# A change to a kernel

A Trainium2 kernel in Tile. Each change is traced through the code before it is run; then its result is given, and at the end why.

## The inputs

From the reference program:

~~~python
D_MODEL = 1024
BATCH = 1
SEQ = 256
DEPTH = 2
CTX_LEN = 256
GRID_W = 64
EPS = 1e-6
ROPE_BASE = 10000.0
Q_BLOCK = 128
MLA_HEADS = 8
MLA_Q_RANK = 384
MLA_KV_RANK = 256
MLA_NOPE = 64
MLA_ROPE = 32
MLA_V = 64
MLA_SCALE = (MLA_NOPE + MLA_ROPE) ** -0.5
GLA_HEADS = 4
GLA_DK = 64
GLA_DV = 128
GLA_GATE_RANK = 16
GLA_GATE_TAU = 16.0
GLA_CHUNK = 64
GLA_QK_W = GLA_HEADS * GLA_DK
GLA_V_W = GLA_HEADS * GLA_DV
NA_HEADS = 8
NA_HEAD_DIM = 64
NA_KH = 8
NA_KW = 16
NA_W = NA_HEADS * NA_HEAD_DIM
NA_SCALE = NA_HEAD_DIM ** -0.5
FFN_HIDDEN = ((8 * D_MODEL + 3 * 256 - 1) // (3 * 256)) * 256
N_BRANCH = 3
MLA_OUT_W = MLA_HEADS * MLA_V
A_SPLITS = (MLA_Q_RANK, MLA_KV_RANK, MLA_ROPE)
B_SPLITS = (GLA_QK_W, GLA_QK_W, GLA_V_W, GLA_V_W, GLA_GATE_RANK, GLA_GATE_RANK)
C_SPLITS = (NA_W, NA_W, NA_W)
GROUP_SPLITS = (sum(A_SPLITS), sum(B_SPLITS), sum(C_SPLITS), N_BRANCH * D_MODEL)
IN_WIDTH = sum(GROUP_SPLITS)
kernel_name = "hybrid_mla_gla_natten_adaln_trunk"
~~~

The reference program's inputs, by name, type and shape:

~~~text
x: float32 [1, 256, 1024]
c: float32 [1, 1024]
ctx: float32 [1, 256, 1024]
c_ctx: float32 [1024]
w_mod: float32 [2, 1024, 6144]
b_mod: float32 [2, 6144]
norm1_w: float32 [2, 1024]
w_in: float32 [2, 1024, 6848]
mla_q_norm_w: float32 [2, 384]
mla_kv_norm_w: float32 [2, 256]
mla_w_q_up: float32 [2, 384, 768]
mla_w_kv_up: float32 [2, 256, 1024]
gla_w_gate_f: float32 [2, 16, 256]
gla_b_gate_f: float32 [2, 256]
gla_w_gate_b: float32 [2, 16, 256]
gla_b_gate_b: float32 [2, 256]
gla_norm_w: float32 [2, 128]
na_rpb: float32 [2, 8, 15, 31]
w_a_o: float32 [2, 512, 1024]
w_b_o: float32 [2, 512, 1024]
w_c_o: float32 [2, 512, 1024]
w_out: float32 [2, 1024, 1024]
norm2_w: float32 [2, 1024]
w_ffn_in: float32 [2, 1024, 5632]
w_ffn_out: float32 [2, 2816, 1024]
final_norm_w: float32 [1024]
~~~

## The kernel

This version passes the check below. Parts that the changes do not touch are left out, as marked.

~~~python
from contextlib import ExitStack
import numpy as np
import concourse.bass as bass
import concourse.tile as tile
from concourse import mybir
from concourse._compat import with_exitstack
F32 = mybir.dt.float32
F32R = mybir.dt.float32r
I32 = mybir.dt.int32
U32 = mybir.dt.uint32
AF = mybir.ActivationFunctionType
ALU = mybir.AluOpType
AX = mybir.AxisListType
L = 2
D = 1024
KD = 8
NT = 512
EPS = 1e-6
MLA_SCALE = 96.0 ** -0.5
HID = 22
CAPS = {"s": 70, "raw": 3, "hi": 3, "lo": 3, "wm": 2, "sm": 24, "b": 8}
HORIZON = {"s": 30000.0, "b": 12000.0, "sm": 20000.0}
SWITCH = 3000.0
EARLY = 4
RAW = 3
FT0 = 6000.0
GROUPS = ((0, 8), (8, 15), (15, 22))
# ... lines 28 to 76 left out
def unit_size(u):
    kind, spec = u
    if kind == "misc":
        return 512
    if kind == "qup":
        return 768
    if kind in ("kup", "vup"):
        return 1024
    return sum(s[2] for s in spec)
class _View:
    def __init__(self, buf, p0, p1, cols, chain, dtype):
        self.buf, self.p0, self.p1, self.cols, self.chain, self.dtype = buf, p0, p1, cols, chain, dtype
    @property
    def shape(self):
        return [self.p1 - self.p0] + list(self.cols.shape)
    def __getitem__(self, idx):
        full = idx if isinstance(idx, tuple) else (idx,)
        p = full[0]
        a, b, _ = p.indices(self.p1 - self.p0)
        cols = self.cols[full[1:]] if len(full) > 1 else self.cols
        return _View(self.buf, self.p0 + a, self.p0 + b, np.asarray(cols), self.chain + (("i", idx),), self.dtype)
    def bitcast(self, dt):
        return _View(self.buf, self.p0, self.p1, self.cols, self.chain + (("b", dt),), dt)
    def rearrange(self, pattern, **kw):
        if pattern == "p a b -> p (a b)":
            cols = self.cols.reshape(-1)
        elif pattern == "p (c s) -> p c s":
            cols = self.cols.reshape(-1, kw["s"])
        else:
            raise ValueError(pattern)
        return _View(self.buf, self.p0, self.p1, cols, self.chain + (("r", pattern, kw),), self.dtype)
    def real(self):
        ap = self.buf.real
        for c in self.chain:
            if c[0] == "i":
                ap = ap[c[1]]
            elif c[0] == "b":
                ap = ap.bitcast(c[1])
            else:
                ap = ap.rearrange(c[1], **c[2])
        return ap
    def region(self):
        c = self.cols
        if self.buf.space == "psum":
            return (0, 128, 0, 1 << 30, None)
        lo, hi = int(c.min()), int(c.max()) + 1
        return (self.p0, self.p1, lo, hi, None if hi - lo == c.size else frozenset(c.reshape(-1).tolist()))
def _meets(a, b):
    if a[1] <= b[0] or b[1] <= a[0] or a[3] <= b[2] or b[3] <= a[2]:
        return False
    if a[4] is None and b[4] is None:
        return True
    sa = a[4] if a[4] is not None else range(a[2], a[3])
    sb = b[4] if b[4] is not None else range(b[2], b[3])
    if a[4] is None:
        return any(x in sa for x in sb)
    return any(x in sb for x in sa) if b[4] is None else not sa.isdisjoint(sb)
class _Buf:
    def __init__(self, tag, shape, dtype, name, space):
        self.tag, self.shape, self.dtype, self.name, self.space = tag, shape, dtype, name, space
        self.reads, self.writes, self.first, self.real, self.slot = [], [], None, None, None
        self.left = 0
        self.used = {}
# ... lines 140 to 142 left out
    def __init__(self, plan, eng):
        self.plan, self.eng = plan, eng
    def __getattr__(self, name):
        return lambda *a, **k: self.plan.record(self.eng, name, a, k)
TABLE = {AF.Exp: 0, AF.Tanh: 0, AF.Ln: 5, AF.Silu: 18}
SEM = {("pe", "pe"): 0.0, ("act", "act"): 130.0, ("dve", "dve"): 125.0, ("act", "dve"): 140.0, ("dve", "act"): 140.0,
       ("pe", "act"): 210.0, ("pe", "dve"): 210.0, ("act", "pe"): 230.0, ("dve", "pe"): 230.0}
class _Plan:
    def __init__(self, caps, horizon):
        self.ops, self.caps, self.horizon = [], caps, horizon
        self.tensor, self.vector, self.scalar, self.sync = (_Engine(self, e) for e in ("pe", "dve", "act", "sp"))
        self.bufs, self.pinned, self.last_pe, self.lead = [], False, None, set()
    def tile(self, tag, shape, dtype, name, space="sbuf"):
        b = _Buf(tag, shape, dtype, name, space)
        self.bufs.append(b)
        n = 1
        for s in shape[1:]:
            n *= s
        return _View(b, 0, shape[0], np.arange(n).reshape(shape[1:]), (), dtype)
    def record(self, eng, name, args, kw):
# ... lines 163 to 178 left out
        w = [v for v in w if isinstance(v, _View)]
        if name == "copy_predicated" or (name == "matmul" and not kw.get("start", True)):
            r.append(w[0])
        deps = set()
# ... lines 183 to 229 left out
    def price(eng, name, w, r, kw):
# ... lines 231 to 244 left out
        if eng == "act":
            c = (50 if psum else 95) + 0.833 * n
            for k in ("bias", "scale"):
                c += 93 if isinstance(kw.get(k), _View) else 0
            return c + (90 if "accum_out" in kw else 0), 0
# ... lines 250 to 256 left out
    def schedule(self):
        ops = self.ops
        n = len(ops)
        for o in ops:
            o.succ, o.ndeps, o.ready, o.end, o.seen = [], len(o.deps), 0.0, None, False
            o.banks = [b for b in o.bufs if b.space == "psum"] if o.eng != "pe" else []
        for o in ops:
# ... lines 264 to 323 left out
        def fits(o, t):
            for b in o.bufs:
                if b.slot is not None:
                    continue
                if b.tag in self.horizon and o.due + lag - t > self.horizon[b.tag]:
                    return False
                have = sum(1 for x in slots[b.tag] if x[2] is None and x[0] <= t)
                rank = 0
# ... lines 332 to 337 left out
                if have <= rank:
                    return False
            return True
        while done < n:
            e = min((x for x in free if cand[x]), key=lambda x: wake.get(x, free[x]))
# ... lines 343 to 426 left out
            if e == "pe":
                o.seen = True
                while pe_at < len(pe_order) and pe_order[pe_at].seen:
                    pe_at += 1
# ... lines 431 to 434 left out
    def emit(self, nc, tc, sb, ps):
        order = self.schedule()
        eng = {"pe": nc.tensor, "dve": nc.vector, "act": nc.scalar, "sp": nc.sync}
        def real(v):
            return v.real() if isinstance(v, _View) else v
        with tc.manual_schedule():
            for o in order:
                for b in o.allocs:
                    pool = ps if b.space == "psum" else sb
                    b.real = pool.tile(b.shape, b.dtype, tag=f"{b.tag}{b.slot[1]}", name=b.name, bufs=1)
                getattr(eng[o.eng], o.name)(*[real(a) for a in o.args], **{k: real(v) for k, v in o.kw.items()})
@with_exitstack
def tile_trunk(ctx: ExitStack, tc: tile.TileContext, xin, wst, wm0, wmt, cbc_in, ct_in, cols_in, fin_in,
               glan_in, gw_in, nab_in, const_in, out):
    nc = _Plan(CAPS, HORIZON)
    def const_tile(shape, dt, tag, name):
        return nc.tile(tag, shape, dt, name)
    def slab(name, dt=F32, shape=None):
        return nc.tile("s", shape or [128, 512], dt, name)
    def wtile(tag, name, dt=F32, shape=None):
        return nc.tile(tag, shape or [128, 1024], dt, name)
    def small(name):
        return nc.tile("sm", [128, 8], F32, name)
    def bank(name, shape=None):
        return nc.tile("b", shape or [128, 512], F32, name, "psum")
    if True:
        units = [layer_units(l) for l in range(L)]
        base = [0, len(units[0])]
        stream = []
        for l in range(L):
            for i, u in enumerate(units[l]):
                stream.append((base[l] + i, unit_size(u)))
                n_out0 = len(u[1]) if u[1] else 0
        def find(l, kind):
            return [i for i, u in enumerate(units[l]) if u[0] == kind]
        seq = []
        outs = find(0, "out")
        last_f2 = find(0, "f2")[-8:]
        for i, u in enumerate(units[0]):
            seq.append((i, unit_size(u)))
            if i == outs[-1]:
                seq += [(j, unit_size(units[0][j])) for j in outs]
            if i == last_f2[-1]:
                seq += [(j, unit_size(units[0][j])) for j in last_f2]
        for i, u in enumerate(units[1]):
            seq.append((base[1] + i, unit_size(u)))
        state = {"pos": 0}
        def take(n_units=1):
            r = []
            for i in range(state["pos"], state["pos"] + n_units):
                idx, n = seq[i]
                raw = wtile("raw", f"raw{i}")
                nc.sync.dma_start(raw[:, :n], wst[idx, :, :n])
                hi = wtile("hi", f"hi{i}", F32R)
                lo = wtile("lo", f"lo{i}", F32R)
                split_to(hi[:, :n], lo[:, :n], raw[:, :n])
                r.append((hi, lo))
            state["pos"] += n_units
            return r if n_units > 1 else r[0]
        const = const_tile([128, 2050], F32, "const", "const")
        ident = const[:, 0:128]
        ones = const[:, 128:256]
        tri = (const[:, 256:384], const[:, 384:512])
        cosT = const[:, 512:768]
        sinT = const[:, 768:1024]
        gmask = (const[:, 1024:1536].bitcast(U32), const[:, 1536:2048].bitcast(U32))
        ct = const_tile([128, 8, 2], F32, "ct", "ct")
        h = []
        for k in range(KD):
            t = slab(f"x{k}")
            nc.sync.dma_start(t, xin[k])
            h.append(t)
        cols = []
        for l in range(L):
            t = const_tile([128, 69], F32, f"cols{l}", f"cols{l}")
            cols.append(t)
        fin = const_tile([128, 8], F32, "fin", "fin")
        cbc = const_tile([128, 2, 1024], F32, "cbc", "cbc")
        zc = const_tile([128, 3], F32, "zc", "zc")
        nc.vector.memset(zc[:, 0:1], 0.0)
        nc.vector.memset(zc[:, 1:2], 1.0)
        zero, one = zc[:, 0:1], zc[:, 1:2]
        warm = slab("warm")
        nc.vector.memset(warm, 0.0)
        wps = bank("warm", [128, 512])
        for _ in range(3):
            nc.tensor.matmul(wps, warm[:, 0:128], warm, start=True, stop=True)
        nc.scalar.activation(zc[:, 2:3], zero, AF.Silu, bias=zero)
        md = [const_tile([128, 2, 48], F32, f"md{l}", f"md{l}") for l in range(L)]
        Acol = [const_tile([128, 2, 16], F32, f"ac{l}", f"ac{l}") for l in range(L)]
        gh = [const_tile([128, 2, 8], F32, f"gh{l}", f"gh{l}") for l in range(L)]
        def mod_finish(l, chunk, vs=(0, 1)):
            s = slice(8 * chunk, 8 * chunk + 8)
            for v in vs:
                nc.vector.tensor_tensor(out=md[l][:, v, s], in0=md[l][:, v, s], in1=cols[l][:, 21 + 8 * chunk : 29 + 8 * chunk], op=ALU.add)
                if chunk in (1, 4):
                    w = 0 if chunk == 1 else 1
                    nc.vector.scalar_tensor_tensor(out=Acol[l][:, v, 8 * w : 8 * w + 8], in0=md[l][:, v, s], scalar=1.0,
                                                   in1=cols[l][:, 8 * w : 8 * w + 8], op0=ALU.add, op1=ALU.mult)
                if chunk == 2:
                    nc.vector.tensor_scalar(out=gh[l][:, v], in0=md[l][:, v, s], scalar1=0.5, scalar2=None, op0=ALU.mult)
        junk = const_tile([128, 1024], mybir.dt.bfloat16, "junk", "junk")
        def mod_jobs(l, chunks, vs):
            jobs = []
            tiles = {}
            def load(m):
                t = wtile("wm", f"wm{l}_{m}")
                nc.sync.dma_start(t, wmt[l, m])
                tiles[m] = t
            ms = [8 * c + i for c in chunks for i in range(8)]
            def job(i):
                def run():
                    if i == 0:
                        load(ms[0])
                    if i + 1 < len(ms):
                        load(ms[i + 1])
                    m = ms[i]
                    t = tiles.pop(m)
                    for v in vs:
                        nc.vector.scalar_tensor_tensor(out=junk, in0=t, scalar=1.0, in1=cbc[:, v], op0=ALU.mult, op1=ALU.mult,
                                                             accum_out=md[l][:, v, m : m + 1])
                    if m % 8 == 7:
                        mod_finish(l, m // 8, vs)
                return run
            return [job(i) for i in range(len(ms))]
        def drive(mains, filler=None, ftotal=1.0, mods=(), head=0.0):
# ... lines 561 to 564 left out
            for _, g in mains:
                for c in g():
                    done += c
                    while filler is not None and fdone < ftotal * (done - head) / (total - head):
# ... lines 569 to 571 left out
                        else:
                            fdone += f
                    nc.pinned = True
                    while mi < nm and mi < nm * done / total:
                        mods[mi]()
                        mi += 1
                    nc.pinned = False
            if filler is not None:
                for _ in filler:
                    pass
            while mi < nm:
                mods[mi]()
                mi += 1
        def gemm(ps, lhs, rhs, ks, width):
            n = len(ks)
            c = 0
            for i, k in enumerate(ks):
                lh, ll = lhs(k)
                rh, rl = rhs(k)
                nc.tensor.matmul(ps, lh, rh, start=(i == 0), stop=False)
                nc.tensor.matmul(ps, lh, rl, start=False, stop=False)
                nc.tensor.matmul(ps, ll, rh, start=False, stop=(i == n - 1))
                c += 3 * max(107, width * 0.42)
                if i % 2 == 1 and i < n - 1:
                    yield c
                    c = 0
            yield c
        def split_to(hi, lo, src):
            nc.scalar.copy(hi, src)
            nc.vector.tensor_tensor(out=lo, in0=src, in1=hi.bitcast(F32), op=ALU.subtract)
        def rsqrt(src, scale, n, name):
            v = small(name + "v")[:, :n]
            a = small(name + "a")[:, :n]
            b = small(name + "b")[:, :n]
            y = small(name + "y")[:, :n]
            nc.vector.tensor_scalar(out=v, in0=src, scalar1=scale, scalar2=EPS, op0=ALU.mult, op1=ALU.add)
            nc.vector.tensor_scalar(out=y.bitcast(I32), in0=v.bitcast(I32), scalar1=-0.5, scalar2=float(0x5F3759DF), op0=ALU.mult, op1=ALU.add)
            for _ in range(3):
                nc.vector.tensor_tensor(out=a, in0=y, in1=y, op=ALU.mult)
                nc.vector.scalar_tensor_tensor(out=b, in0=a, scalar=-0.5, in1=v, op0=ALU.mult, op1=ALU.mult)
                nc.vector.scalar_tensor_tensor(out=y, in0=b, scalar=1.5, in1=y, op0=ALU.add, op1=ALU.mult)
            return y
        def rstd(accs, n, scale, name):
            ps = bank(name + "p", [128, 512])
            for j in range(n // 128):
                for i, a in enumerate(accs):
                    nc.tensor.matmul(ps[:, j : j + 1], a[:, 128 * j : 128 * j + 128], one, start=(i == 0), stop=(i == len(accs) - 1))
            return rsqrt(ps[:, : n // 128], scale, n // 128, name)
        def spread(y, n, name):
            dg = slab(name + "d")
            for j in range(n // 128):
                nc.vector.tensor_scalar(out=dg[:, 128 * j : 128 * j + 128], in0=ident, scalar1=y[:, j : j + 1], scalar2=None, op0=ALU.mult)
            bc = bank(name + "b", [128, 512])
            nc.tensor.matmul(bc[:, :n], ones, dg[:, :n], start=True, stop=True)
            return bc
        def rstd_bc(accs, n, scale, name, res):
            y = rstd(accs, n, scale, name)
            yield 900
            res.append(spread(y, n, name))
            yield 900
        def square_acc(accs, src, i, n, name, apart=True):
            t = slab(name)[:, : src.shape[-1]]
            nc.scalar.activation(t, src, AF.Square, bias=zero)
            if 0 < i < n - 1 or (i == n - 1 and not apart):
                nc.vector.tensor_tensor(out=accs[0], in0=accs[0], in1=t, op=ALU.add)
            else:
                accs.append(t)
        def norm_mod(l, which, v, c0, n, acc, hs, uh, ul, name, res=None):
            res = [] if res is None else res
            yield from rstd_bc(acc, n, 1.0 / D, name, res)
            bc = res[0]
            sh0 = 0 if which == 0 else 24
            for k in range(KD):
                t = slab(f"{name}t{k}")[:, :n]
                hi, lo, sh = uh[k][:, c0 : c0 + n], ul[k][:, c0 : c0 + n], md[l][:, v, sh0 + k : sh0 + k + 1]
                nc.vector.scalar_tensor_tensor(out=t, in0=hs[k][:, c0 : c0 + n], scalar=Acol[l][:, v, 8 * which + k : 8 * which + k + 1],
                                               in1=bc[:, :n], op0=ALU.mult, op1=ALU.mult)
                nc.scalar.activation(hi, t, AF.Identity, bias=sh)
                nc.vector.scalar_tensor_tensor(out=lo, in0=t, scalar=sh, in1=hi.bitcast(F32), op0=ALU.add, op1=ALU.subtract)
            yield 100
        def softmax_items(lat_only, S_fn, V, heads, bias_fn, fin_fn, name):
            items = [(hp, s, q, e) for hp in range(heads // 2) for s in range(1 if lat_only else 2) for q in range(2) for e in range(2)]
            P, PT = {}, {}
            def st_S(it):
                hp, s, q, e = it
                hh = 2 * hp + e
                nk = 512 if s == 0 else 256
                k0 = 0 if s == 0 else 256
                ps = bank(f"{name}s{hh}_{s}_{q}", [128, 512])
                S_fn(ps[:, :nk], hh, 256 * s + 128 * q, k0, nk)
                if s == 0 and bias_fn is not None:
                    bias_fn(ps, hh, q)
                m = small("m")
                nc.vector.tensor_reduce(out=m[:, 1:2], in_=ps[:, :nk], op=ALU.max, axis=AX.X, negate=True)
                p = slab(f"{name}p{hh}_{s}_{q}")
                nc.scalar.activation(p[:, :nk], ps[:, :nk], AF.Exp, bias=m[:, 1:2], accum_out=m[:, 2:3])
# ... lines 668 to 671 left out
            def st_T(it):
                hp, s, q, e = it
                n = 4 if s == 0 else 2
                p = P.pop(it)
                if q == 0:
                    PT[hp, s, e] = [slab(f"{name}pt{hp}_{s}_{e}_{a}", shape=[128, 2, 256]) for a in range(n // 2)]
                ps = bank(f"{name}t{hp}_{s}_{q}_{e}", [128, 4, 128])
                for k in range(n):
                    nc.tensor.transpose(ps[:, k], p[:, 128 * k : 128 * k + 128], ident)
                for a in range(n // 2):
                    nc.scalar.copy(PT[hp, s, e][a][:, :, 128 * q : 128 * q + 128], ps[:, 2 * a : 2 * a + 2])
                return 107 * n
# ... lines 684 to 710 left out
        NF = 5
        wrow, fr, fw, rraw = {}, {}, {}, {}
        homes = ["raw", "raw", "raw", "hi", "hi", "hi", "lo", "lo", "lo", "raw", "raw", "raw", "hi", "hi", "wm", "wm"]
        def load_rows(chunk, m):
            for half in range(2):
                t = wtile(homes.pop(0), f"wmr{chunk}{m}{half}", shape=[128, 4, 256])
                nc.sync.dma_start(t, wm0[chunk, m, half])
                wrow[chunk, m, half] = t
        def load_first(q):
            for p in range(3):
                t = slab(f"fr{p}{q}", shape=[128, 2, 256])
                for i in range(2 * p, min(2 * p + 2, NF)):
                    nc.sync.dma_start(t[:, i % 2], wst[i, :, 256 * q : 256 * q + 256])
                fr[p, q] = t
        def split_first(q):
            for p in range(3):
                n = min(2, NF - 2 * p)
                hi, lo = slab("fh", F32R, [128, 2, 256]), slab("fl", F32R, [128, 2, 256])
                split_to(hi[:, :n], lo[:, :n], fr[p, q][:, :n])
                fw[p, q] = (hi, lo)
        def row_sums(sets):
            ps = bank("mr")
            for i, (chunk, m) in enumerate(sets):
                for half in range(2):
                    w = wrow.pop((chunk, m, half))
                    for j in range(4):
                        nc.tensor.matmul(ps[32 * j : 32 * j + 32, 256 * i : 256 * i + 256], ctp[:, 4 * half + j], w[:, j], start=(half == 0), stop=(half == 1))
            row = slab("mrow")
            nc.scalar.copy(row[:, : 256 * len(sets)], ps[:, : 256 * len(sets)])
            return row
        def row_cols(sets, row):
            pt = bank("mt", [128, 4, 2])
            c = cols[0]
            for i in range(2 * len(sets)):
                nc.tensor.matmul(pt[:, i], row[:, 128 * i : 128 * i + 128], sel, start=True, stop=True)
            for i in range(2 * len(sets)):
                chunk, m = sets[i // 2]
                k = 2 * m + i % 2
                if chunk:
                    nc.vector.tensor_scalar(out=md[0][:, :, 8 + k], in0=pt[:, i], scalar1=c[:, 29 + k : 30 + k], scalar2=None, op0=ALU.add)
                    nc.vector.tensor_scalar(out=Acol[0][:, :, k], in0=md[0][:, :, 8 + k], scalar1=1.0, scalar2=c[:, k : k + 1], op0=ALU.add, op1=ALU.mult)
                else:
                    nc.vector.tensor_scalar(out=shp[:, k, 0:2], in0=pt[:, i], scalar1=c[:, 21 + k : 22 + k], scalar2=None, op0=ALU.add)
        def raw_u(k):
            a, b = slab(f"xh{k}", F32R), slab(f"xl{k}", F32R)
            for v in range(2):
                cv = slice(256 * v, 256 * v + 256)
                nc.scalar.activation(a[:, cv], h[k][:, cv], AF.Identity, bias=zero, scale=Acol[0][:, v, k : k + 1])
                nc.vector.scalar_tensor_tensor(out=b[:, cv], in0=h[k][:, cv], scalar=Acol[0][:, v, k : k + 1], in1=a[:, cv].bitcast(F32),
                                               op0=ALU.mult, op1=ALU.subtract)
            rraw[k] = (a, b)
        uh = [slab(f"uh0_{k}", F32R) for k in range(KD)]
        ul = [slab(f"ul0_{k}", F32R) for k in range(KD)]
        def final_u(k):
            for v in range(2):
                cv, s = slice(256 * v, 256 * v + 256), shp[:, k, v : v + 1]
                t = slab(f"n0t{k}")[:, :256]
                nc.vector.scalar_tensor_tensor(out=t, in0=h[k][:, cv], scalar=Acol[0][:, v, k : k + 1], in1=bcs[:, cv], op0=ALU.mult, op1=ALU.mult)
                nc.scalar.activation(uh[k][:, cv], t, AF.Identity, bias=s)
                nc.vector.scalar_tensor_tensor(out=ul[k][:, cv], in0=t, scalar=s, in1=uh[k][:, cv].bitcast(F32), op0=ALU.add, op1=ALU.subtract)
        nc.pinned = True
        nc.sync.dma_start(ct, ct_in)
        nc.sync.dma_start(const[:, 0:256], const_in[:, 0:256])
        nc.sync.dma_start(cols[0], cols_in[0])
        nc.pinned = False
        load_rows(1, 0)
        load_first(0)
        ctp = slab("ctp", shape=[128, 8, 32])
        nc.vector.memset(ctp, 0.0)
        shp = slab("shp", shape=[128, 8, 32])
        nc.vector.memset(shp, 0.0)
        nc.scalar.activation(ctp[:, :, 0:2], ct, AF.Silu, bias=zero)
        sel = small("sel")[:, 0:2]
        nc.vector.tensor_tensor(out=sel, in0=ident[:, 0:2], in1=ident[:, 32:34], op=ALU.add)
        for i in (64, 96):
            nc.vector.tensor_tensor(out=sel, in0=sel, in1=ident[:, i : i + 2], op=ALU.add)
        for m in range(1, 4):
            load_rows(1, m)
            load_first(m)
        for m in range(4):
            load_rows(0, m)
        def warm_up(n):
            for _ in range(n):
                nc.tensor.matmul(wps, warm[:, 0:128], warm, start=True, stop=True)
        row_cols([(1, 0)], row_sums([(1, 0)]))
        warm_up(2)
        zps = [bank(f"zf{i}") for i in range(NF)]
        plan = {0: [(1, 1)], 2: [(1, 2), (1, 3)], 4: [(0, 0), (0, 1)], 6: [(0, 2), (0, 3)]}
        accs = []
        for k in range(KD):
            square_acc(accs, h[k], k, KD, f"sq0_{k}")
        for k in range(KD):
            if k % 2 == 0:
                split_first(k // 2)
            raw_u(k)
            ws = [[x[:, i % 2, 128 * (k % 2) : 128 * (k % 2) + 128] for x in fw[i // 2, k // 2]] for i in range(NF)]
            for i in range(NF):
                nc.tensor.matmul(zps[i], ws[i][0], rraw[k][0], start=(k == 0), stop=False)
                nc.tensor.matmul(zps[i], ws[i][1], rraw[k][0], start=False, stop=False)
            if k in plan:
                row = row_sums(plan[k])
            if k == 3:
                y = rstd(accs, 512, 1.0 / D, "n0")
            if k == 7:
                pb = [bank("zb"), bank("zb")]
                for p in range(3):
                    n = min(2, NF - 2 * p)
                    o = pb[p // 2][:, 256 * (p % 2) : 256 * (p % 2) + 128 * n]
                    for r in range(2):
                        for j in range(4):
                            kk = 4 * r + j
# ... lines 822 to 826 left out
            for i in range(NF):
                nc.tensor.matmul(zps[i], ws[i][0], rraw[k][1], start=False, stop=(k == KD - 1))
            if k in plan:
                row_cols(plan[k], row)
            if k == 4:
                bc = spread(y, 512, "n0")
                bcs = slab("n0s")
                nc.scalar.copy(bcs, bc)
            if k == 6:
                for kk in range(4):
# ... lines 837 to 840 left out
        for i in range(NF):
            nc.tensor.matmul(pt[:, i], rows[i // 4][:, 128 * (i % 4) : 128 * (i % 4) + 128], sel, start=True, stop=True)
        zb = slab("zbc", shape=[128, NF, 2])
        nc.vector.tensor_copy(zb, pt)
        zts = []
        for i in range(NF):
            t = slab("zt0")
            nc.vector.tensor_tensor(out=t, in0=zps[i], in1=bcs, op=ALU.mult)
            for v in range(2):
                cv = slice(256 * v, 256 * v + 256)
                nc.vector.tensor_scalar(out=t[:, cv], in0=t[:, cv], scalar1=zb[:, i, v : v + 1], scalar2=None, op0=ALU.add)
            zts.append(t)
# ... lines 853 to 857 left out
        for i in range(4):
            nc.sync.dma_start(cbc[:, i // 2, 512 * (i % 2) : 512 * (i % 2) + 512], cbc_in[i : i + 1].partition_broadcast(128))
        nc.pinned = True
        nc.scalar.activation(cbc[:, 0], cbc[:, 0], AF.Silu, bias=zero)
        nc.scalar.activation(cbc[:, 1], cbc[:, 1], AF.Silu, bias=zero)
        nc.pinned = False
        nc.sync.dma_start(const[:, 256:2050], const_in[:, 256:2050])
        nc.sync.dma_start(fin, fin_in)
        h = None
        pre = None
        for l in range(L):
            last = l == L - 1
            NQ = 256 if last else 512
            nq = NQ // 128
            gw = const_tile([128, 512], F32R, "gw", f"gw{l}")
            gwr = slab("gwr")
            nc.sync.dma_start(gwr[0:98], gw_in[l])
            nc.scalar.copy(gw[0:98], gwr[0:98])
            nc.vector.tensor_scalar(out=gwr[64:98], in0=gwr[64:98], scalar1=const[64:98, 2048:2049], scalar2=None, op0=ALU.mult)
            nc.vector.scalar_tensor_tensor(out=gw[64:98], in0=gw[64:98].bitcast(F32), scalar=const[64:98, 2049:2050], in1=gwr[64:98],
                                           op0=ALU.mult, op1=ALU.add)
            gn = const_tile([128, 128], F32, "gn", f"gn{l}")
            nc.sync.dma_start(gn, glan_in[l])
            cl = cols[l]
            def fm(n, evac, nk=8, hi=uh, lo=ul, cols_n=128):
                def g():
                    w = take()
                    ps = bank("z")
                    yield from gemm(ps[:cols_n, :n], lambda k: (w[0][:, cols_n * k : cols_n * (k + 1)], w[1][:, cols_n * k : cols_n * (k + 1)]),
                                    lambda k: (hi[k][:, :n], lo[k][:, :n]), range(nk), n)
                    evac(ps)
                return (nk * 3 * max(107, n * 0.42), g)
            def tm(ntok, evac):
                def g():
                    w = take(2)
                    for t in range(ntok):
                        ps = bank("zt")
                        yield from gemm(ps[:, :256], lambda k: (uh[k][:, 128 * t : 128 * t + 128], ul[k][:, 128 * t : 128 * t + 128]),
                                        lambda k: (w[k // 4][0][:, 256 * (k % 4) : 256 * (k % 4) + 256], w[k // 4][1][:, 256 * (k % 4) : 256 * (k % 4) + 256]),
                                        range(8), 256)
                        evac(t, ps)
                return (ntok * 24 * 109, g)
            qf, kf = [], []
            accq, acck = [], []
            def ev_qd(i):
                def e(ps):
                    square_acc(accq, ps[:, :NQ], i, 3, f"sqq{i}", False)
                    t = slab(f"qf{i}")
                    nc.scalar.activation(t[:, :NQ], ps[:, :NQ], AF.Identity, bias=zero, scale=cl[:, 16 + i : 17 + i])
                    qf.append(t)
                return e
            def ev_kd(i):
                def e(ps):
                    square_acc(acck, ps, i, 2, f"sqk{i}", False)
                    t = slab(f"kf{i}")
                    nc.scalar.activation(t, ps, AF.Identity, bias=zero, scale=cl[:, 19 + i : 20 + i])
                    kf.append(t)
                return e
            lra = slab("lra", F32R)
            kr = slab("kr", F32R)
            def rope(x, r, n):
                sw = slab("ropesw")
                nc.vector.stream_shuffle(out=sw[r, :256], in_=x[r, :256], mask=[(i + 16) % 32 for i in range(32)])
                nc.vector.tensor_tensor(out=x[r, :256], in0=x[r, :256], in1=cosT[r], op=ALU.mult)
                nc.vector.tensor_tensor(out=sw[r, :256], in0=sw[r, :256], in1=sinT[r], op=ALU.mult)
                nc.vector.tensor_tensor(out=x[r, :256], in0=x[r, :256], in1=sw[r, :256], op=ALU.add)
            def ev_misc(ps):
                nc.scalar.copy(lra[0:32], ps[0:32])
                nc.vector.tensor_tensor(out=lra[32:64], in0=ps[0:32], in1=lra[0:32].bitcast(F32), op=ALU.subtract)
                nc.scalar.copy(lra[64:96], lra[0:32].bitcast(F32))
                nc.scalar.activation(lra[96:98], const[96:98, 1024:1536], AF.Identity, bias=one[96:98], scale=0.0)
                x = slab("krx")
                nc.vector.tensor_copy(x[0:32], ps[32:64])
                rope(x, slice(0, 32), 512)
                nc.scalar.copy(kr[0:32], x[0:32])
                nc.scalar.copy(kr[32:64], kr[0:32].bitcast(F32))
                nc.vector.tensor_tensor(out=kr[64:96], in0=x[0:32], in1=kr[0:32].bitcast(F32), op=ALU.subtract)
                nc.scalar.copy(kr[96:128], kr[64:96].bitcast(F32))
            nk2, nq2, nkl = [], [], []
            up, dn = slice(0, 64), slice(64, 128)
            def ev_nk(ps):
                for r, z in ((up, dn), (dn, up)):
                    t, lo = slab("nkh", F32R), slab("nkl", F32R)
                    nc.scalar.copy(t[r], ps[r])
                    nc.vector.tensor_tensor(out=lo[r], in0=ps[r], in1=t[r].bitcast(F32), op=ALU.subtract)
                    nc.scalar.copy(t[z], t[r].bitcast(F32))
                    nc.vector.tensor_copy(lo[z], lo[r].bitcast(F32))
                    nk2.append(t)
                    nkl.append(lo)
            def ev_nq(ps):
                for r, z in ((up, dn), (dn, up)):
                    t = slab("nq", F32R)
                    nc.scalar.activation(t[r, :NQ], ps[r, :NQ], AF.Copy, scale=0.125)
                    nc.vector.scalar_tensor_tensor(out=t[z, :NQ], in0=ps[r, :NQ], scalar=0.125, in1=t[r, :NQ].bitcast(F32),
                                                   op0=ALU.mult, op1=ALU.subtract)
                    nq2.append(t)
            gates = {}
            def ev_gate(key):
                def e(ps):
                    t = slab("gt")
                    nc.scalar.activation(t[:, :NQ], ps[:, :NQ], AF.Tanh, bias=zero, scale=0.5)
                    gates[key] = t
                return e
# ... lines 961 to 986 left out
            def per_head(d, hh, name):
                if last and hh % 2:
                    d[hh] = d[hh - 1][0], NQ
                else:
                    d[hh] = slab(name, F32R), 0
                t, o = d[hh]
                return lambda r: t[r, o : o + NQ]
            def qup():
# ... lines 995 to 998 left out
                for i, (kind, h0) in enumerate(tiles):
# ... lines 1000 to 1005 left out
                    if kind == "n":
                        for j, (r, z) in enumerate(((up, dn), (dn, up))):
                            t = per_head(q2, h0 + j, "q2")
                            nc.scalar.activation(t(r), ps[r, :NQ], AF.Copy, scale=MLA_SCALE)
                            nc.vector.scalar_tensor_tensor(out=t(z), in0=ps[r, :NQ], scalar=MLA_SCALE, in1=t(r).bitcast(F32),
                                                           op0=ALU.mult, op1=ALU.subtract)
                    else:
                        x, xh, xl = slab("qrx"), slab("qrh", F32R), slab("qrl", F32R)
                        nc.scalar.activation(x[:, :NQ], ps[:, :NQ], AF.Copy, scale=MLA_SCALE)
                        rope(x, slice(0, 128), NQ)
                        split_to(xh[:, :NQ], xl[:, :NQ], x[:, :NQ])
                        for j in range(4):
                            t = per_head(qr, h0 + j, "qr")
                            b = slice(32 * j, 32 * j + 32)
                            nc.vector.tensor_copy(t(slice(0, 32)), xh[b, :NQ].bitcast(F32))
                            nc.vector.tensor_copy(t(slice(32, 64)), xl[b, :NQ].bitcast(F32))
                            nc.scalar.copy(t(slice(64, 96)), xh[b, :NQ].bitcast(F32))
                            nc.scalar.copy(t(slice(96, 128)), xl[b, :NQ].bitcast(F32))
            def kup():
                w = take()
                for i in range(4):
                    ps = bank("ku")
                    yield from gemm(ps, lambda k: (w[0][:, 256 * i + 128 * k : 256 * i + 128 * k + 128], w[1][:, 256 * i + 128 * k : 256 * i + 128 * k + 128]),
                                    lambda k: kn[k], range(2), 512)
                    for j, (r, z) in enumerate(((up, dn), (dn, up))):
                        t, lo = k2[2 * i + j], kl[2 * i + j] = slab("k2", F32R), slab("kl", F32R)
                        nc.scalar.copy(t[r], ps[r])
                        nc.vector.tensor_tensor(out=lo[r], in0=ps[r], in1=t[r].bitcast(F32), op=ALU.subtract)
                        nc.scalar.copy(t[z], t[r].bitcast(F32))
                        nc.vector.tensor_copy(lo[z], lo[r].bitcast(F32))
            def vup():
                w = take()
                for t in range(4):
                    ps = bank("vu")
                    yield from gemm(ps, lambda k: (kn[k][0][:, 128 * t : 128 * t + 128], kn[k][1][:, 128 * t : 128 * t + 128]),
                                    lambda k: (w[0][:, 512 * k : 512 * k + 512], w[1][:, 512 * k : 512 * k + 512]), range(2), 512)
                    v = slab(f"vm{t}")
                    nc.scalar.copy(v, ps)
                    vm.append(v)
            drive([(11700, qup), (5200, kup), (5200, vup)])
            yA = ([None] * 4, [None] * 4)
            def mla_S(ps, hh, q0, k0, nkk):
                (t, o), (tr, _) = q2[hh], qr[hh]
                c, kc = slice(o + q0, o + q0 + 128), slice(k0, k0 + nkk)
                nc.tensor.matmul(ps, t[:, c], k2[hh][:, kc], start=True, stop=False)
                nc.tensor.matmul(ps, t[:, c], kl[hh][:, kc], start=False, stop=False)
                nc.tensor.matmul(ps, tr[:, c], kr[:, kc], start=False, stop=True)
            nv = [None] * 4
            gv = [None] * 4
            gs = [None] * 4
            qq, kk = [None] * 4, [None] * 4
            def ev_v(dst, g):
                def e(t, ps):
                    if dst[t] is None:
                        dst[t] = slab("tv")
                    nc.scalar.copy(dst[t][:, 256 * g : 256 * g + 256], ps[:, :256])
                return e
            def ev_g(g):
                def e(t, ps):
                    if gs[t] is None:
                        gs[t] = slab(f"gs{t}")
                    th = slab("gth")
                    d = gs[t][:, 256 * g : 256 * g + 256]
                    nc.scalar.activation(th[:, :256], ps[:, :256], AF.Tanh, bias=zero, scale=0.5)
                    nc.vector.scalar_tensor_tensor(out=d, in0=th[:, :256], scalar=1.0, in1=ps[:, :256], op0=ALU.add, op1=ALU.mult)
                    for j in range(2):
                        dj = gs[t][:, 256 * g + 128 * j : 256 * g + 128 * j + 128]
                        nc.vector.tensor_tensor(out=dj, in0=dj, in1=gn, op=ALU.mult)
                return e
            def ev_dup(dst, i, n, scale):
                def e(ps):
                    for j in range(2):
                        t = slab("gqk")
                        src = ps[64 * j : 64 * j + 64, :n]
                        if scale == 1.0:
                            nc.scalar.copy(t[0:64, :n], src)
                            nc.vector.tensor_copy(t[64:128, :n], src)
                        else:
                            nc.scalar.activation(t[0:64, :n], src, AF.Copy, scale=scale)
                            nc.vector.tensor_scalar(out=t[64:128, :n], in0=src, scalar1=scale, scalar2=None, op0=ALU.mult)
                        dst[2 * i + j] = t
                return e
            def gla_decays():
                las, sp = [], []
                for t in range(4):
                    ps = bank("gz", [128, 512])
                    nc.tensor.matmul(ps, lra[0:98, 128 * t : 128 * t + 128], gw[0:98], start=True, stop=True)
                    a = slab("gab")
                    la = slab("gla")
                    nc.scalar.activation(a, ps, AF.Abs, bias=zero)
                    nc.vector.tensor_scalar(out=la, in0=ps, scalar1=0.0, scalar2=None, op0=ALU.min)
                    nc.scalar.activation(a, a, AF.Exp, bias=zero, scale=-1.0)
                    las.append(la)
                    sp.append(a)
                    yield 860
                for la, a in zip(las, sp):
                    nc.scalar.activation(a, a, AF.Ln, bias=one)
                    nc.vector.tensor_tensor(out=la, in0=la, in1=a, op=ALU.subtract)
                yield las
            dec = const_tile([128, 4, 8], F32, "dec", f"dec{l}")
            def gla_prep(las):
                for hh in range(4):
                    if hh % 2 == 0:
                        pc = [bank("gc", [128, 512]) for _ in range(2)]
                        for j in range(2):
                            for t in range(4):
                                for d in range(2):
                                    nc.tensor.matmul(pc[j][64 * d : 64 * d + 64, 128 * t : 128 * t + 128],
                                                     las[t][:, 128 * (hh + j) + 64 * d : 128 * (hh + j) + 64 * d + 64], tri[d], start=True, stop=True)
                    ps = pc[hh % 2]
                    ec, ei = slab("gec"), slab("gei")
                    nc.scalar.activation(ec, ps, AF.Exp, bias=zero)
                    nc.scalar.activation(ei, ps, AF.Exp, bias=zero, scale=-1.0)
                    ecv = ec.rearrange("p (c s) -> p c s", s=64)
                    nc.vector.tensor_copy(dec[0:64, hh], ecv[0:64, :, 63])
# ... lines 1121 to 1124 left out
            def fin_A(i, ps, w):
                yA[0][i], yA[1][i] = slab("yah", F32R), slab("yal", F32R)
                split_to(yA[0][i][:, :w], yA[1][i][:, :w], ps)
            def fill1():
                yield from softmax_items(last, mla_S, vm, 8, None, fin_A, "ma")
# ... lines 1130 to 1167 left out
            def na_S(ps, hh, q0, k0, nkk):
                nc.tensor.matmul(ps, nq2[hh][:, q0 : q0 + 128], nk2[hh][:, k0 : k0 + nkk], start=True, stop=False)
                nc.tensor.matmul(ps, nq2[hh][:, q0 : q0 + 128], nkl[hh][:, k0 : k0 + nkk], start=False, stop=True)
            def na_load(hh):
                t = slab(f"nab{hh}", shape=[128, 2, 256])
                nc.sync.dma_start(t, nab_in[l, hh])
                nbias[hh] = t
            def na_bias(ps, hh, q):
                if hh == 0 and q == 0:
                    na_load(0)
                if q == 0 and hh + 1 < 8:
                    na_load(hh + 1)
                nc.vector.tensor_tensor(out=ps[:, :256], in0=ps[:, :256], in1=nbias[hh][:, q], op=ALU.add)
            def fin_C(i, ps, w):
                yCf[i] = slab("ycf")
                nc.scalar.copy(yCf[i][:, :w], ps)
            def fill2():
                yield from softmax_items(last, na_S, nv, 8, na_bias, fin_C, "na")
# ... lines 1186 to 1302 left out
            def split_C():
                for i in range(4):
                    yC[0][i], yC[1][i] = slab("ych", F32R), slab("ycl", F32R)
                    split_to(yC[0][i][:, :NQ], yC[1][i][:, :NQ], yCf[i][:, :NQ])
                    yCf[i] = None
                yield 1
# ... lines 1309 to 1320 left out
            def resid(n, ps, c0, w, col, acc, nm):
                nc.vector.scalar_tensor_tensor(out=h[n][:, c0 : c0 + w], in0=ps, scalar=col, in1=h[n][:, c0 : c0 + w], op0=ALU.mult, op1=ALU.add)
                if acc is not None:
                    square_acc(acc, h[n][:, c0 : c0 + w], n, KD, nm, last or c0 > 0)
            def wout(v, acc):
                c0 = 256 * v
                def mk(n):
                    def g():
                        w = take()
                        ps = bank("wo")
                        yield from gemm(ps[:, :256], lambda k: (w[0][:, 128 * k : 128 * k + 128], w[1][:, 128 * k : 128 * k + 128]),
                                        lambda k: (mh[k][:, c0 : c0 + 256], ml[k][:, c0 : c0 + 256]), range(8), 256)
                        resid(n, ps[:, :256], c0, 256, gh[l][:, v, n : n + 1], acc, "n2sq")
                        if last:
                            raw_mod(n)
                    return g
# ... lines 1337 to 1340 left out
            def raw_mod(k):
                a, sh = Acol[l][:, 0, 8 + k : 9 + k], md[l][:, 0, 24 + k : 26 + k]
                nc.scalar.activation(rh[k][:, 256:258], sh, AF.Identity, bias=zero)
                nc.vector.tensor_tensor(out=rl[k][:, 256:258], in0=sh, in1=rh[k][:, 256:258].bitcast(F32), op=ALU.subtract)
                nc.scalar.activation(rh[k][:, :256], h[k][:, :256], AF.Identity, bias=zero, scale=a)
                nc.vector.scalar_tensor_tensor(out=rl[k][:, :256], in0=h[k][:, :256], scalar=a, in1=rh[k][:, :256].bitcast(F32),
                                               op0=ALU.mult, op1=ALU.subtract)
# ... lines 1348 to 1357 left out
            def ffn_gemm(ws, ps, c0, w, raw):
                ah, al = (rh, rl) if raw else (uh, ul)
                return gemm(ps[:, c0 : c0 + w], lambda k: (ws[0][:, 128 * k : 128 * k + 128], ws[1][:, 128 * k : 128 * k + 128]),
                            lambda k: (ah[k][:, c0 : c0 + w], al[k][:, c0 : c0 + w]), range(8), w)
# ... lines 1362 to 1378 left out
            def ffn_in_tile(j):
                def g():
                    wg, wu = take(2)
                    pgt, pu = bank("fg"), bank("fu")
                    raw = last and j < RAW
                    for ww, ps in ((wg, pgt), (wu, pu)):
                        yield from ffn_gemm(ww, ps, 0, 258 if raw else NQ, raw)
                    ffn_hidden(j, pgt, pu, raw)
                return (48 * max(107, NQ * 0.42), g)
# ... lines 1388 to 1402 left out
            def ffn_in_first():
                def g():
                    ws = list(take(2)) + [take()]
                    ps = [bank(n) for n in ("fg", "fu", "fg")]
                    for c0 in (0, 256):
                        for i in range(3):
                            yield from ffn_gemm(ws[i], ps[i], c0, 256, False)
                    ffn_hidden(0, ps[0], ps[1], False)
                    wu, pu = take(), bank("fu")
                    yield from ffn_gemm(wu, pu, 0, 512, False)
                    ffn_hidden(1, ps[2], pu, False)
                return (96 * 215, g)
            def ffn_out_tile(gi, n, c0, w, acc):
                j0, j1 = GROUPS[gi]
                def g():
                    wt = take()
                    ps = bank("fo")
                    yield from gemm(ps[:, c0 : c0 + w], lambda j: (wt[0][:, 128 * (j - j0) : 128 * (j - j0) + 128], wt[1][:, 128 * (j - j0) : 128 * (j - j0) + 128]),
                                    lambda j: (hid[j][0][:, c0 : c0 + w], hid[j][1][:, c0 : c0 + w]), range(j0, j1), w)
                    for v in range(2):
                        a, b = max(c0, 256 * v), min(c0 + w, 256 * v + 256)
                        if b > a:
                            resid(n, ps[:, a:b], a, b - a, md[l][:, v, 40 + n : 41 + n], acc, "n1sq")
                return ((j1 - j0) * 3 * max(107, w * 0.42), g)
# ... lines 1427 to 1470 left out
    sb = ctx.enter_context(tc.tile_pool(name="sb", bufs=1))
    ps = ctx.enter_context(tc.tile_pool(name="ps", bufs=1, space=bass.MemoryType.PSUM))
    nc.emit(tc.nc, tc, sb, ps)
def _constants(np):
# ... lines 1475 to 1489 left out
    c[:, 1024:1536] = np.tile(le, (1, 4))
    c[:, 1536:2048] = np.tile(ge, (1, 4))
# ... lines 1492 to 1534 left out
    def colt(v):
        return v.reshape(-1, 128).T
# ... lines 1537 to 1557 left out
_INS = ["xin", "wst", "wm0", "wmt", "cbc", "ct", "cols", "fin", "glan", "gw", "nab", "const"]
def kernel(**inputs):
# ... lines 1560 to 1567 left out
    for name in _INS:
        a = arrays[name]
        feeds[f"in_{name}"] = a
        args.append(nc.dram_tensor(f"in_{name}", a.shape, _mybir.dt.from_np(a.dtype), kind="ExternalInput").ap())
    args.append(nc.dram_tensor("out", (256, 1024), _mybir.dt.float32, kind="ExternalOutput").ap())
# ... lines 1573 to 1578 left out
~~~

## The check

Each version is built for the chip and then run in the instruction-level simulator with its race detector on. The run must end, and the outputs must be finite and agree with the reference within bounds. A version can fail by a data race, a semaphore race, a deadlock, NaN or inf, wrong values, a read of memory that it has not written, or a refusal by the build. The simulator fills memory that was never written with NaN and refuses most reads of bytes that still belong to an earlier tile. Tile gives a tile its slot at its first write; tiles of one tag take their slots in the order in which the code first writes them, while other ready work may be reordered; a deadlock over slots is found when the kernel is built.

## Change 1, to the kernel above

~~~diff
--- before.py
+++ after.py
@@ -498,6 +498,7 @@
         cosT = const[:, 512:768]
         sinT = const[:, 768:1024]
         gmask = (const[:, 1024:1536].bitcast(U32), const[:, 1536:2048].bitcast(U32))
+        ones_r = const_tile([128, 128], F32R, "onesr", "onesr")
         ct = const_tile([128, 8, 2], F32, "ct", "ct")
         h = []
         for k in range(KD):
@@ -618,11 +619,18 @@
                     nc.tensor.matmul(ps[:, j : j + 1], a[:, 128 * j : 128 * j + 128], one, start=(i == 0), stop=(i == len(accs) - 1))
             return rsqrt(ps[:, : n // 128], scale, n // 128, name)
         def spread(y, n, name):
-            dg = slab(name + "d")
-            for j in range(n // 128):
-                nc.vector.tensor_scalar(out=dg[:, 128 * j : 128 * j + 128], in0=ident, scalar1=y[:, j : j + 1], scalar2=None, op0=ALU.mult)
+            m = n // 128
+            dh, dl = slab(name + "d", F32R), slab(name + "e", F32R)
+            yh, yl = small(name + "h").bitcast(F32R)[:, :m], small(name + "l")[:, :m]
+            nc.vector.tensor_copy(yh, y[:, :m])
+            nc.vector.tensor_tensor(out=yl, in0=y[:, :m], in1=yh.bitcast(F32), op=ALU.subtract)
+            for j in range(m):
+                c = slice(128 * j, 128 * j + 128)
+                nc.vector.tensor_scalar(out=dh[:, c], in0=ident, scalar1=yh.bitcast(F32)[:, j : j + 1], scalar2=None, op0=ALU.mult)
+                nc.scalar.activation(dl[:, c], ident, AF.Copy, scale=yl[:, j : j + 1])
             bc = bank(name + "b", [128, 512])
-            nc.tensor.matmul(bc[:, :n], ones, dg[:, :n], start=True, stop=True)
+            nc.tensor.matmul(bc[:, :n], ones_r, dh[:, :n], start=True, stop=False)
+            nc.tensor.matmul(bc[:, :n], ones_r, dl[:, :n], start=False, stop=True)
             return bc
         def rstd_bc(accs, n, scale, name, res):
             y = rstd(accs, n, scale, name)
@@ -779,6 +787,7 @@
         nc.vector.memset(ctp, 0.0)
         shp = slab("shp", shape=[128, 8, 32])
         nc.vector.memset(shp, 0.0)
+        nc.vector.tensor_copy(ones_r, ones)
         nc.scalar.activation(ctp[:, :, 0:2], ct, AF.Silu, bias=zero)
         sel = small("sel")[:, 0:2]
         nc.vector.tensor_tensor(out=sel, in0=ident[:, 0:2], in1=ident[:, 32:34], op=ALU.add)
~~~

### Trace

1. The diff, hunk by hunk.
 - Hunk 1: a new const tile `ones_r`, [128,128] F32R, tag `onesr`, 512 bytes a partition, asked for in the set-up code.
 - Hunk 2, `spread`: one slab `dg` F32 becomes two slabs `dh`, `dl` F32R. Two `sm` tiles `yh`, `yl` are added. The diagonal is built on VectorE (`dh`) and ScalarE (`dl`). One F32 matmul becomes two F32R matmuls into the same bank.
 - Hunk 3: `nc.vector.tensor_copy(ones_r, ones)` after the memset of `shp`.

2. Who writes `ones_r`, and before which read? The write reads `ones = const[:, 128:256]`. Its DMA is `nc.sync.dma_start(const[:, 0:256], const_in[:, 0:256])`, recorded earlier under `nc.pinned = True`. The first reader is `bc = spread(y, 512, "n0")` at k == 4, recorded much later. `norm_mod` reaches `spread` through `rstd_bc`, later still. All 128 rows and 128 columns are written. The later DMA of `const[:, 256:2050]` touches disjoint columns. No unwritten byte is read.

3. Space. The printed tiles, bytes per partition:
 - `s`: 70 × 2048 = 143360. `raw`, `hi`, `lo`: 9 × 4096 = 36864. `wm`: 8192. `sm`: 24 × 32 = 768. Sum 189184.
 - `const`: 2050 × 4 = 8200, padded to 8224. `ct` 64. `cols`: 276 padded to 288, twice, 576. `fin` 32. `cbc` 8192. `zc` 12 padded to 32. Sum 206304.
 - `md` 2 × 384 = 768. `Acol` 2 × 128 = 256. `gh` 2 × 64 = 128. `junk` 2048. `gw` 2048. `gn` 512. `dec` 128. Sum 212192.
 - Adding 512 for `ones_r` gives 212704. The Trainium skill's SBUF page puts usable space at 224 − 16, about 208 KiB = 212992 bytes. At most a few hundred bytes remain. The sum fits, though a further const tile in the left-out lines, or a slightly smaller real limit, would decide otherwise. Nothing printed shows either. The extra slab and the two extra smalls use capped tags, so they add no bytes.

4. The split of y, with m = 4 for n = 512. `nc.vector.tensor_copy(yh, y[:, :m])` writes 4 F32R columns: y rounded. `yl = y[:, :m] - yh.bitcast(F32)` is the remainder in F32. `rsqrt` returns a tile sliced to n // 128 = 4 columns, so `y[:, :m]` is the whole of it. For n = 256, m = 2 and the same holds. Is y written through before the copy? The last Newton step writes `y`, and the plan records a dependency by region, for a DVE read after a DVE write; Tile supplies the wait.

5. View mechanics. `small(name + "h").bitcast(F32R)[:, :m]` has the chain bitcast, then index. `real()` applies `ap.bitcast` to the tile itself, where the printed passing lines bitcast already sliced views. Does a bare tile take it? `ec.rearrange("p (c s) -> p c s", s=64)` applies an AP method straight to a bare tile, and bare tiles are passed as operands. Both dtypes have 4 bytes, so no column arithmetic changes. `yh.bitcast(F32)[:, j : j + 1]` gives a [128,1] F32 scalar. That the bare tile has `bitcast` is inferred, not printed; a small build risk stays.

6. The loop. j = 0: c = 0:128, `dh` = ident × yh column 0, `dl` = ident × yl column 0. j = 1: 128:256. j = 3, last: 384:512. Together 512 columns, the whole of `dh[:, :n]` and `dl[:, :n]`. For n = 256, j = 0 and 1 fill 0:256, exactly what the matmuls read. No unwritten column reaches the PE.

7. Legality of `nc.scalar.activation(dl[:, c], ident, AF.Copy, scale=yl[:, j : j + 1])`. Printed uses of AF.Copy have an immediate scale; printed pointer scales go with AF.Identity. The skill's ScalarE page says scale can be an immediate or a [128,1] per-partition pointer, with no function excepted. Its table page says that id 128 gets Copy operand handling. `price` reads `kw.get(k)` for "scale" as a possible `_View`, so the plan handles it. No bias is passed, as in other Copy calls. This form is acceptable on what is stated. Copy needs no change of table set.

8. F32R operands. Every producer writes as F32R: `ones_r` by tensor_copy, `dh` by tensor_scalar, `dl` by ScalarE. Both sides of each matmul are F32R, so no F32/F32R mix. `ones` is 1.0, exact under rounding. `dh` holds an already rounded value or 0, so its second rounding loses nothing.

9. PSUM. `matmul(bc, ones_r, dh, start=True, stop=False)` then `matmul(bc, ones_r, dl, start=False, stop=True)`, both on columns 0:n of one bank, n ≤ 512. Could another start=True fall in that bank between them? The bank belongs to `bc` alone while it lives. The plan orders the second after the first, since `start=False` adds `w[0]` to the reads, and the PE completes matmuls in program order. The reader `nc.scalar.copy(bcs, bc)` depends on both writes.

10. Values. Column q of ones^T · diag is the sum over partitions of diag's column q, which is y of that token: yh + round(yl). The residual error is the F32R rounding of a remainder, far below y itself. The result matches the old F32 product closely.

11. Slots. Old peak in `spread`: y and one slab. New: y, yh, yl and two slabs. In `rsqrt` four smalls (v, a, b, y) are live at once; by the time yh and yl appear v, a, b are finished, so three are live, under four. In `sm` 24 slots are available. For slabs at k = 4: x 8, `fr` 12, `fh`/`fl` 6, rraw at most 10, two squares or so, ctp, shp, mrow, warm, dh, dl, bcs: about 45 of 70, with uh and ul not yet needed or 16 more at worst, 61. Later calls sit in `norms` and around, whose lines are left out, and `fits` is partly left out; the peak there cannot be formed. The printed part refuses an allocation when `have <= rank`, which keeps slots back for other work. One brief extra slab gives no shown stall.

12. Engine neighbours. The new ScalarE writes to `dl` and VectorE writes to `dh` go to different tiles; both are joined by the matmuls through their recorded deps. All crossings are through Tile tiles, which generate waits. `tensor_copy(ones_r, ones)` sits between a memset and the Silu of ctp with no shared bytes. No wait of the removed `dg` code was used elsewhere.

13. Weighing. No certain fault emerges. The riskiest points are the SBUF total, at most a few hundred bytes under the limit on the printed tiles (step 3), then AF.Copy with a pointer scale (step 7) and the slab peak in unseen lines (step 11). The riskiest new access is the PE read of `ones_r`, closed by `nc.vector.tensor_copy(ones_r, ones)` ahead of every `spread`. The forecast is a pass, with a build refusal for space as the main alternative.

Verdict before the run: it passes the check (chance of passing: 80 in 100).

### Result

The version passed the check. It also gave the right result on a Trainium2 chip.

## Why change 1 passed

A near version read memory that it had not written, or went out of bounds:

~~~text
RuntimeError: Attempt to read data for sbuf tensor const_63 (id: 6) accessed memory that's uninitialized
~~~

From that version to this one:

~~~diff
--- before.py
+++ after.py
@@ -500,5 +500,4 @@
         gmask = (const[:, 1024:1536].bitcast(U32), const[:, 1536:2048].bitcast(U32))
         ones_r = const_tile([128, 128], F32R, "onesr", "onesr")
-        nc.vector.tensor_copy(ones_r, ones)
         ct = const_tile([128, 8, 2], F32, "ct", "ct")
         h = []
@@ -789,4 +788,5 @@
         shp = slab("shp", shape=[128, 8, 32])
         nc.vector.memset(shp, 0.0)
+        nc.vector.tensor_copy(ones_r, ones)
         nc.scalar.activation(ctp[:, :, 0:2], ct, AF.Silu, bias=zero)
         sel = small("sel")[:, 0:2]
~~~

The easiest place to break was the first read of `const`. `ones` is only a view, `const[:, 128:256]`, and its bytes arrive by `nc.sync.dma_start(const[:, 0:256], const_in[:, 0:256])`, which the code records after the tile declarations and the helper functions. In the passing version `nc.vector.tensor_copy(ones_r, ones)` stands after that DMA, next to the memset of `shp`, so the plan has a write of those columns to depend on.

The near version had the same copy directly after the declaration of `ones_r`, before any write of `const` was recorded. A read's dependency can only point back to an earlier recorded write, so the copy's read had nothing to wait for. The message names `const_63` as uninitialized. The copy is the line that differs and it reads `const`, which fits the message.

The deciding rule comes from the code and the message: a read is ordered only behind writes recorded before it, and the simulator refuses most reads of unwritten bytes.

The rest of `spread` holds as well. The loop fills columns 0 to n of `dh` and `dl` before the matmuls read them. The first matmul has `start=True` and the second `start=False` on the same columns of one bank, and the PSUM page of the Trainium skill gives overwrite, then accumulate, for that pair.

The trace in hindsight. The forecast was right. Step 2 decided it: it named the DMA of `const[:, 0:256]` as recorded earlier than the copy and `spread` as the later reader. The items of step 11, 8 + 12 + 6 + 10 + 2 + ctp, shp, mrow, warm, dh, dl, bcs (7), make the 45 it states, and 61 with the 16. The pass settles the doubts on space (step 3), on `bitcast` of a bare tile (step 5), on `AF.Copy` with a pointer scale (step 7) and on the slab peak (step 11). Steps 3 and 11 leaned on totals whose lines are partly left out, and step 5 on an inference.

To carry over. When a change adds a copy from a view of a constant tile in code that records operations in order, check that the DMA filling those columns is recorded before the copy, not merely that the view is already defined.
